# A change to a kernel

A Trainium2 kernel in Tile. Each change is traced through the code before it is run; then its result is given, and at the end why.

## The inputs

From the reference program:

~~~python
D_MODEL = 1024
BATCH = 1
SEQ = 1024
DEPTH = 1
DEC_BATCH = 8
DEC_SEQ = 16
PAST_LEN = 1024
CHUNK = 64
Q_BLOCK = 128
HG_HEADS = 4
HG_DK = 128
HG_DV = 128
MLA_HEADS = 4
MLA_NOPE = 128
MLA_ROPE = 64
MLA_V = 128
Q_LORA = 384
KV_LORA = 256
ROPE_THETA = 10000.0
MLA_SCALE = (MLA_NOPE + MLA_ROPE) ** -0.5
MIX_WIDTH = HG_HEADS * HG_DV + MLA_HEADS * MLA_V
IN_WIDTH = 2 * HG_HEADS * HG_DK + 2 * HG_HEADS * HG_DV + Q_LORA + KV_LORA + MLA_ROPE
D_FF = 2816
CONV_W = 3
EPS = 1e-6
kernel_name = 'hymba_hgrn2_mla_convglu_adaln_stream_step'
_drawn_inputs = setup_inputs
def setup_inputs(seed: int = 0) -> dict:
    key = jax.random.key(seed)
    ks = jax.random.split(key, 26)
    D = D_MODEL
    L = DEPTH
    def nrm(k, shape, scale):
        return jax.random.normal(k, shape, jnp.float32) * scale
    return {
        'x_prompt': nrm(ks[0], (BATCH, SEQ, D), 1.0),
        'x_sample': nrm(ks[1], (DEC_BATCH, DEC_SEQ, D), 1.0),
        'c_prompt': nrm(ks[2], (BATCH, D), 1.0),
        'c_sample': nrm(ks[3], (DEC_BATCH, D), 1.0),
        'cache_kv_latent': nrm(ks[4], (L, DEC_BATCH, PAST_LEN, KV_LORA), 1.0),
        'cache_k_rope': nrm(ks[5], (L, DEC_BATCH, PAST_LEN, MLA_ROPE), 1.0),
        'state_hgrn': nrm(ks[6], (L, DEC_BATCH, HG_HEADS, HG_DK, HG_DV), 0.5),
        'state_ffn_conv': nrm(ks[7], (L, DEC_BATCH, CONV_W - 1, D_FF), 1.0),
        'w_ada': nrm(ks[8], (L, D, 6 * D), 0.5 * D ** -0.5),
        'b_ada': nrm(ks[9], (L, 6 * D), 0.01),
        'norm_mix_gain': 1.0 + nrm(ks[10], (L, D), 0.02),
        'w_in': nrm(ks[11], (L, D, IN_WIDTH), D ** -0.5),
        'hg_lb_logits': nrm(ks[12], (L + 1, HG_HEADS * HG_DK), 0.1),
        'hg_norm_gain': 1.0 + nrm(ks[13], (L, HG_DV), 0.02),
        'mla_q_norm_gain': 1.0 + nrm(ks[14], (L, Q_LORA), 0.02),
        'mla_kv_norm_gain': 1.0 + nrm(ks[15], (L, KV_LORA), 0.02),
        'w_uq': nrm(ks[16], (L, Q_LORA, MLA_HEADS * (MLA_NOPE + MLA_ROPE)), Q_LORA ** -0.5),
        'w_uk': nrm(ks[17], (L, KV_LORA, MLA_HEADS, MLA_NOPE), KV_LORA ** -0.5),
        'w_uv': nrm(ks[18], (L, KV_LORA, MLA_HEADS, MLA_V), KV_LORA ** -0.5),
        'w_out': nrm(ks[19], (L, MIX_WIDTH, D), MIX_WIDTH ** -0.5),
        'norm_ffn_gain': 1.0 + nrm(ks[20], (L, D), 0.02),
        'w_up': nrm(ks[21], (L, D, 2 * D_FF), D ** -0.5),
        'conv_w': nrm(ks[22], (L, CONV_W, D_FF), CONV_W ** -0.5),
        'conv_b': nrm(ks[23], (L, D_FF), 0.01),
        'w_down': nrm(ks[24], (L, D_FF, D), D_FF ** -0.5),
        'final_norm_gain': 1.0 + nrm(ks[25], (D,), 0.02),
    }
def setup_inputs(seed=0):
    import zlib
    import numpy as np
    out = dict(_drawn_inputs(seed))
    spreads = {}
    factors = {'cache_kv_latent': 5.074,
     'cache_k_rope': 8.0,
     'norm_mix_gain': 2.996,
     'hg_norm_gain': 8.0,
     'mla_q_norm_gain': 8.0,
     'mla_kv_norm_gain': 3.011,
     'w_uq': 2.827,
     'w_uk': 3.138,
     'norm_ffn_gain': 8.876,
     'conv_b': 37.322,
     'final_norm_gain': 7.757}
    for name, (base, spread) in spreads.items():
        noise = np.random.default_rng([zlib.crc32(name.encode()), seed]).standard_normal(out[name].shape)
        drawn = base * np.exp(spread * noise) if base else spread * noise
        out[name] = __import__('jax').numpy.asarray(drawn.astype(out[name].dtype))
    for name, factor in factors.items():
        out[name] = (out[name] * factor).astype(out[name].dtype)
    return out
~~~

## The kernel

This version passes the check below. Parts that the changes do not touch are left out, as marked.

~~~python
import math
from contextlib import ExitStack
import numpy as np
import concourse.bacc as bacc
import concourse.bass as bass
import concourse.tile as tile
from concourse import mybir
from concourse.bass_utils import run_bass_kernel_spmd
F32 = mybir.dt.float32
F32R = mybir.dt.float32r
U8 = mybir.dt.uint8
AF = mybir.ActivationFunctionType
ALU = mybir.AluOpType
AX = mybir.AxisListType
P = 128
DM = 1024
SEQ = 1024
NB = 8
DS = 16
NSMP = NB * DS
T = SEQ + NSMP
PAST = 1024
HH = 4
QL = 384
KVL = 256
ROPE = 64
DFF = 2816
NFF = DFF // P
EPS = 1e-6
SCALE = (128 + 64) ** -0.5
HSCALE = 128 ** -0.5
KT = DM // P
TG = 384
NTG = 3
NT = T // P
EXT = 2 + SEQ + NB * (DS + 2)
CV = EXT - 2
NEG = -3.0e38
SH1, SC1, G1, SH2, SC2, G2 = range(6)
ADA_BLOCKS = (
# ... lines 41 to 45 left out
V_BADA = 0
V_GMIX = 48
V_GFFN = 56
V_GFIN = 64
V_QG = 72
V_KVG = 75
V_HGG = 77
V_LB = 78
V_CW = 86
V_CB = 152
NV = 174
LEVELS = (0, 1, 2, 4, 8, 16)
def _masks():
# ... lines 59 to 61 left out
    for i, h in enumerate(LEVELS):
        if h == 0:
            ok = s[:, None] == t[None, :]
        else:
            ok = (
                (s[:, None] // (2 * h) == t[None, :] // (2 * h))
# ... lines 68 to 70 left out
        m[:, i] = ok
    return m
def _rope_tables():
    half = ROPE // 2
    inv = (10000.0 ** (-np.arange(half) / half)).astype(np.float32)
    pos = np.concatenate([np.arange(SEQ), np.tile(PAST + np.arange(DS), NB)]).astype(np.float32)
    ang = (pos[None, :] * inv[:, None]).astype(np.float32)
    cos = np.cos(ang.astype(np.float64)).astype(np.float32)
    sin = np.sin(ang.astype(np.float64)).astype(np.float32)
    return np.tile(cos, (4, 1)), np.concatenate([-sin, sin, -sin, sin], 0)
def layout(i):
# ... lines 82 to 95 left out
    def unit(a):
        return a.reshape(a.shape[0] // P, P, a.shape[1]).transpose(1, 0, 2)
    def cols(a, o, n=P):
        return unit(a[:, o:o + n])
    kp = w[:, 2688:2752]
    r["w_in"] = c(np.stack(
        [cols(w, o + P * h) for h in range(HH) for o in (512, 1536, 0)]
        + [cols(w, 2048 + P * j) for j in range(5)]
        + [unit(np.concatenate([kp, kp], 1))]
    ))
    r["w_hi"] = c(np.stack([cols(w, 1024 + 256 * p, 256) for p in range(2)]))
# ... lines 107 to 110 left out
    ))
    r["w_uk"] = c(unit(g["w_uk"][0].reshape(KVL, HH * P)))
    r["w_uv"] = c(unit(g["w_uv"][0].reshape(KVL, HH * P)))
    r["w_ukT"] = c(g["w_uk"][0].transpose(2, 1, 0))
    lat = g["cache_kv_latent"][0]
    r["lat"] = c(lat.reshape(NB, 8, P, KVL).transpose(0, 2, 1, 3))
# ... lines 117 to 119 left out
    r["st_c"] = c(g["state_ffn_conv"][0].reshape(NB, 2, NFF, P).transpose(3, 2, 0, 1))
    wo = g["w_out"][0]
    r["w_out"] = c(np.stack([cols(wo, P * d) for d in range(KT)]))
    wu = g["w_up"][0]
    r["w_up"] = c(np.stack([np.stack([cols(wu, P * j), cols(wu, DFF + P * j)]) for j in range(NFF)]))
    r["w_down"] = c(g["w_down"][0].reshape(NFF, P, DM))
    def ch(a):
        return a.reshape(-1, P).T
    r["vecs"] = c(np.concatenate([
        ch(g["b_ada"][0]), ch(g["norm_mix_gain"][0]), ch(g["norm_ffn_gain"][0]),
# ... lines 130 to 139 left out
    co, si = _rope_tables()
    r["rope"] = c(np.stack([co, si]))
    return r
OUTS = {
    "y": (KT, P, T),
# ... lines 145 to 150 left out
def unlayout(o):
# ... lines 152 to 155 left out
    c = np.ascontiguousarray
    return (
        c(y[:SEQ]).reshape(1, SEQ, DM),
        c(y[SEQ:]).reshape(NB, DS, DM),
# ... lines 160 to 168 left out
class Layer:
    def __init__(self, tc, I, O, ctx):
        self.tc, self.nc, self.I, self.O = tc, tc.nc, I, O
        e = ctx.enter_context
        self.cp = e(tc.tile_pool(name="cp", bufs=1))
        self.wp = e(tc.tile_pool(name="wp", bufs=1))
        self.up = e(tc.tile_pool(name="up", bufs=1))
        self.pp = e(tc.tile_pool(name="pp", bufs=1, space=bass.MemoryType.PSUM))
        self.dp = e(tc.tile_pool(name="dp", bufs=1, space=bass.MemoryType.DRAM))
        self.n = 0
        self.lab = "k"
        self.bg, self.slow = [], []
    def name(self, s):
        self.n += 1
        import sys
        f = sys._getframe(2).f_code.co_name
        return f"{f}_{s}{self.n}"
    def u(self, shape=(P, T), dt=F32, s="u"):
        return self.up.tile(list(shape), dt, tag="u", bufs=24, name=self.name(s))
    def b(self, shape=(P, T), dt=F32, s="b"):
        return self.up.tile(list(shape), dt, tag="b", bufs=12, name=self.name(s))
    def s(self, shape, dt=F32):
        return self.up.tile(list(shape), dt, tag="s", bufs=5, name=self.name("s"))
    def t(self, n=1, k="t"):
        return self.up.tile([P, n], F32, tag="t", bufs=12, name=self.name(k))
    def ps(self, tag="mm"):
        return self.pp.tile([P, 512], F32, tag=tag, bufs=4, name=self.name(tag))
    def const(self, shape, dt=F32):
        return self.cp.tile(list(shape), dt, name=self.name("c"))
    def step(self, n):
        for _ in range(n):
            self.advance(self.bg)
        for _ in range(2):
            self.advance(self.slow)
    def advance(self, gens):
        for g in list(gens):
            if next(g, self) is self:
                gens.remove(g)
    def drain(self, gens=None):
        while gens or (gens is None and self.bg):
            self.advance(gens or self.bg)
    def wload(self, src, shape, eng=None):
        nc = self.nc
        raw, hi, lo = self.w(shape), self.w(shape, F32R), self.w(shape, F32R)
        nc.sync.dma_start(raw, src)
        nc.scalar.copy(hi, raw)
        (eng or nc.gpsimd).tensor_sub(lo, raw, hi.bitcast(F32))
        return hi, lo
    def w(self, shape, dt=F32):
        return self.wp.tile(list(shape), dt, tag="w", bufs=7, name=self.name("w"))
    def split(self, hi, lo, raw):
        self.nc.scalar.copy(hi, raw)
        self.nc.vector.tensor_sub(lo, raw, hi.bitcast(F32))
    def mm3(self, out, w, x, start, stop):
        mm = self.nc.tensor.matmul
        mm(out, lhsT=w[0], rhs=x[0], start=start, stop=False)
        mm(out, lhsT=w[0], rhs=x[1], start=False, stop=False)
        mm(out, lhsT=w[1], rhs=x[0], start=False, stop=stop)
    def rstd(self, r, v, l):
        nc = self.nc
        nc.scalar.activation(l, v, AF.Ln)
        nc.scalar.activation(r, l, AF.Exp, scale=-0.5)
        nc.vector.tensor_mul(l, r, r)
        nc.vector.scalar_tensor_tensor(l, v, -0.5, l, op0=ALU.mult, op1=ALU.mult)
        nc.vector.scalar_tensor_tensor(r, l, 1.5, r, op0=ALU.add, op1=ALU.mult)
    def ms(self, v, sq, n, tag="bg"):
        nc = self.nc
        w = sq.shape[-1]
        for o in range(0, w, 512):
            m = min(512, w - o)
            p = self.ps(tag)
            nc.tensor.matmul(p[:, :m], lhsT=self.ones, rhs=sq[:, o:o + m], start=True, stop=True)
            nc.vector.tensor_scalar(v[:, o:o + m], p[:, :m], 1.0 / n, EPS, op0=ALU.mult, op1=ALU.add)
    def explog(self):
        self.tc.keep_in_program_order(self.nc.scalar.preload_act_table_set("natural_log_exp_and_others"))
    def constants(self):
        nc, I = self.nc, self.I
# ... lines 246 to 252 left out
        ct = self.s([P, KT, 32])
        nc.sync.dma_start(ct, I["c"])
        nc.sync.dma_start(self.vec, I["vecs"])
        nc.sync.dma_start(cst, I["cst"])
        mf = self.s([P, len(LEVELS), 32])
        nc.sync.dma_start(mf, I["msk"])
        nc.vector.tensor_copy(self.msk, mf)
        sg = self.s([P, KT, 32])
# ... lines 261 to 263 left out
        V = self.vec
# ... lines 265 to 278 left out
        nc.vector.tensor_scalar(self.omlb, self.lb, -1.0, 1.0, op0=ALU.mult, op1=ALU.add)
    def ada_load(self, b, new=None):
        w = [(new or self.u)([P, 4, 256], s="wa") for _ in range(2)]
        for i in range(2):
            self.nc.sync.dma_start(w[i], self.I["w_ada"][b, :, 4 * i:4 * i + 4])
        return w
    def ada(self, b, w):
        nc = self.nc
        part = self.ps("bg")
# ... lines 288 to 296 left out
        res = self.ps("bg")
        for j in range(2):
            nc.tensor.matmul(res[:, 9 * j:9 * j + 9], lhsT=sb[:, P * j:P * j + P], rhs=self.sel, start=True, stop=True)
        for j, (m, i) in enumerate(ADA_BLOCKS[b]):
# ... lines 301 to 303 left out
            if m in (SC1, SC2):
                g = (V_GMIX if m == SC1 else V_GFFN) + i
                nc.vector.tensor_scalar(o, r, bias, self.vec[:, g:g + 1], op0=ALU.add, op1=ALU.mult)
            else:
                nc.vector.tensor_scalar_add(o, r, bias)
        yield
    def ada_rest(self):
        for b in range(8, 24):
            w = self.ada_load(b, self.b)
            yield
            yield from self.ada(b, w)
    def smod(self, m, i):
        return self.mod[:, m, i, 1:9].unsqueeze(2).to_broadcast([P, NB, DS])
    def modulate(self, t, kt, sc, sh, lo, hi):
        nc = self.nc
        n = min(hi, SEQ)
        if n > lo:
            nc.scalar.activation(t[:, lo:n], t[:, lo:n], AF.Identity, bias=self.mod[:, sh, kt, 0:1], scale=self.mod[:, sc, kt, 0:1])
        if hi > SEQ:
            v = t[:, SEQ:T].rearrange("p (b t) -> p b t", t=DS)
            nc.vector.tensor_mul(v, v, self.smod(sc, kt))
            nc.vector.tensor_add(v, v, self.smod(sh, kt))
    def front(self):
        nc, I = self.nc, self.I
        self.lab = "fr"
        cs = [slice(TG * g, TG * g + TG) for g in range(NTG)]
        xs = [self.b(s="x") for _ in range(KT)]
        acc, v, r = self.b(), self.b(), self.b()
        def load(g):
            for kt in range(KT):
                nc.sync.dma_start(xs[kt][:, cs[g]], I["x"][kt, :, cs[g]])
        def stats(g):
            for kt in range(KT):
                self.sumsq(acc[:, cs[g]], xs[kt][:, cs[g]], kt == 0, nc.vector)
            self.ms(v[:, cs[g]], acc[:, cs[g]], DM, "mm")
            self.rstd(r[:, cs[g]], v[:, cs[g]], acc[:, cs[g]])
# ... lines 340 to 347 left out
        banks = [self.ps("mm") for _ in range(4)] + [self.ps("bg") for _ in range(2)]
        def prep(kt, g):
            x = xs[kt]
            nc.gpsimd.tensor_mul(x[:, cs[g]], x[:, cs[g]], r[:, cs[g]])
            self.modulate(x, kt, SC1, SH1, TG * g, TG * g + TG)
            self.split(h[kt][0][:, cs[g]], h[kt][1][:, cs[g]], x[:, cs[g]])
        def mult(kt, g):
            for i in range(2):
                self.mm3(banks[3 * i + g][:, :TG], (ws[i][0][:, kt], ws[i][1][:, kt]), (h[kt][0][:, cs[g]], h[kt][1][:, cs[g]]), kt == 0, kt == KT - 1)
# ... lines 357 to 381 left out
        return outs
    def unit(self, j, scale=None, steps=3, new=None):
        nc = self.nc
        w = self.wload(self.I["w_in"][j], [P, KT, P])
# ... lines 386 to 414 left out
    def hgrn(self, hd, hf, hg, hq, v):
        nc, I = self.nc, self.I
# ... lines 417 to 431 left out
        A = self.s([P, NT, 32])
        AF_ = self.b([P, NT, P], s="AF")
        nc.gpsimd.memset(AF_, 0.0)
        for li, h in enumerate(LEVELS + (32,)):
# ... lines 436 to 438 left out
            else:
                X = self.b(s="X")
                def vw(a, i):
                    return a[:, :ns].rearrange("p (n two h) -> p n two h", two=2, h=h)[:, :, i]
# ... lines 443 to 452 left out
                ts = vw(Pa, 1)[:, :, h - 1:h].to_broadcast([P, n, h])
                nc.gpsimd.tensor_add(vw(Sa, 0), vw(Sa, 0), ts)
                nc.vector.tensor_add(vw(Pa, 1), vw(Pa, 1), tf)
                xl = xr = X
            yield
            pb = self.ps("bg")
# ... lines 459 to 473 left out
            if h == 0:
                nc.vector.tensor_mul(A, pv, mb)
            else:
                nc.vector.copy_predicated(A[:, :nt], mb, pv)
            yield
        for c in range(0, P, 32):
            nc.vector.tensor_copy(AF_[c:c + 32, :, c:c + 32], A[c:c + 32])
        X = self.b([P, 8, 2, 64], s="X")
        def half(a, i):
            return a[:, :SEQ].rearrange("p (j c t) -> p j c t", c=2, t=64)[:, :, i]
        nc.scalar.activation(X[:, :, 0], half(Sa, 0), AF.Exp)
        nc.scalar.activation(X[:, :, 1], half(Pa, 1), AF.Exp)
# ... lines 486 to 494 left out
        pb = self.ps("bg")
# ... lines 496 to 498 left out
        yield
        nc.gpsimd.tensor_mul(Sa, Sa, k)
        nc.vector.tensor_mul(hq, hq, Pa)
        kn = self.b([P, NT, P], s="kn")
        for o in range(0, NT, 4):
            m = min(4, NT - o)
            pb = self.ps("bg")
# ... lines 506 to 509 left out
        S = self.b([P, 8, P], s="S")
        for o in range(0, 8, 4):
            pb = self.ps("bg")
            for j in range(o, o + 4):
                nc.tensor.matmul(pb[:, P * (j - o):P * (j - o) + P], lhsT=kn[:, j], rhs=v[:, j], start=True, stop=True)
            for j in range(o, o + 4):
                u = pb[:, P * (j - o):P * (j - o) + P]
                if j == 0:
                    nc.vector.tensor_copy(S[:, 0], u)
                else:
                    nc.vector.scalar_tensor_tensor(S[:, j], S[:, j - 1], Pa[:, P * j + P - 1:P * j + P], u, op0=ALU.mult, op1=ALU.add)
            yield
        nc.scalar.dma_start(self.O["sp_o"][hd], S[:, 7])
        vb = self.b([P, NB, P], s="vb")
        nc.gpsimd.tensor_mul(vb, v[:, 8:9].to_broadcast([P, NB, P]), self.bmask.unsqueeze(2).to_broadcast([P, NB, P]))
        sn = self.b([P, NB, P], s="sn")
        dec = Pa[:, SEQ:].rearrange("p (b t) -> p b t", t=DS)[:, :, DS - 1:DS].to_broadcast([P, NB, P])
        nc.gpsimd.tensor_mul(sn, s0, dec)
        for o in range(0, NB, 4):
            pb = self.ps("bg")
# ... lines 530 to 536 left out
            pb = self.ps("bg")
# ... lines 538 to 551 left out
        vv, r = self.b(s="vv"), self.b(s="r")
        self.ms(vv, sq, P)
        yield
        self.rstd(r, vv, sq)
        nc.gpsimd.tensor_mul(gate, gate, ot)
        nc.vector.tensor_mul(ot, gate, r)
        nc.scalar.dma_start(self.mix[hd], ot)
        yield
    def phase_b(self):
        self.mix = [self.dp.tile([P, T], F32, name=self.name("mix")) for _ in range(8)]
        first = self.front()
        vs = [None] * HH
        for hd in range(HH):
            if hd == 0:
                hf, hg = first
            else:
                hf, hg = self.unit(3 * hd), self.unit(3 * hd + 1)
            hq = self.unit(3 * hd + 2, HSCALE)
            if hd % 2 == 0:
                vs[hd], vs[hd + 1] = self.vpair(hd // 2)
            self.drain()
            self.bg.append(self.hgrn(hd, hf, hg, hq, vs[hd]))
            if hd == 0:
                self.slow.append(self.ada_rest())
    def normed(self, tiles, g, n):
        nc, V = self.nc, self.vec
        acc, sq = self.b(s="acc"), self.b(s="sq")
        nc.scalar.activation(acc, tiles[0], AF.Square)
        for t in tiles[1:]:
            nc.scalar.activation(sq, t, AF.Square)
            nc.vector.tensor_add(acc, acc, sq)
        yield
        v, r = self.b(s="v"), sq
        self.ms(v, acc, n)
        yield
        self.rstd(r, v, acc)
        yield
        for i, t in enumerate(tiles):
            nc.vector.scalar_tensor_tensor(t, t, V[:, g + i:g + i + 1], r, op0=ALU.mult, op1=ALU.mult)
    def rope(self, t):
        nc = self.nc
        q = self.b(s="rq")
        for i in range(4):
            d, e = 32 * i, 32 * (i ^ 1)
            nc.sync.dma_start(q[d:d + 32], t[e:e + 32])
        yield
        nc.gpsimd.tensor_mul(t, t, self.cos)
        nc.vector.tensor_mul(q, q, self.sin)
        nc.vector.tensor_add(t, t, q)
        yield
    def latent_q(self, cq):
        yield from self.normed(cq, V_QG, QL)
        for t in cq:
            hi, lo = self.u(dt=F32R, s="cqh"), self.u(dt=F32R, s="cql")
            self.split(hi, lo, t)
            self.cqs.append((hi, lo))
            yield
    def latent_kv(self, lat):
        nc = self.nc
        yield from self.normed(lat, V_KVG, KVL)
        for j, t in enumerate(lat):
            nc.scalar.dma_start(self.O["lat_o"][j], t)
            hi, lo = self.b([P, SEQ], F32R, s="lh"), self.b([P, SEQ], F32R, s="ll")
            self.split(hi, lo, t[:, :SEQ])
            nc.gpsimd.tensor_copy(self.lat_s[:, j], t[:, SEQ:])
            self.lats.append((hi, lo))
            yield
    def rope_k(self, kp):
        nc = self.nc
        yield from self.rope(kp)
        nc.scalar.dma_start(self.O["kpe_o"], kp[:ROPE])
        self.kph, self.kpl = self.b([P, SEQ], F32R, s="kh"), self.b([P, SEQ], F32R, s="kl")
        self.split(self.kph, self.kpl, kp[:, :SEQ])
        nc.gpsimd.tensor_copy(self.kp_s, kp[:, SEQ:])
        yield
    def rope_q(self, h, rr):
        nc = self.nc
        yield from self.rope(rr)
        a, b = self.u([P, SEQ], F32R, s="qs"), self.u([P, SEQ], F32R, s="qs")
        nc.scalar.copy(a[:64], rr[:64, :SEQ])
        nc.vector.tensor_sub(a[64:], rr[:64, :SEQ], a[:64].bitcast(F32))
        nc.scalar.copy(b[64:], rr[64:, :SEQ])
        nc.vector.tensor_sub(b[:64], rr[64:, :SEQ], b[64:].bitcast(F32))
        self.qs[h], self.qs[h + 1] = a, b
        for j in range(2):
            src = rr[64 * j:64 * j + 64, SEQ:].rearrange("p (b t) -> p b t", t=DS)
            for d in range(2):
                nc.vector.tensor_copy(self.qp_s[64 * d:64 * d + 64, :, h + j], src)
        yield
    def mla_in(self):
        nc, I, V = self.nc, self.I, self.vec
        cq = [self.unit(12 + j, steps=4) for j in range(3)]
        kp = self.unit(17, steps=4)
        self.drain()
        self.smp = self.b([P, 7, P], s="smp")
        self.lat_s, self.kp_s, self.qn_s = self.smp[:, :2], self.smp[:, 2], self.smp[:, 3:]
        self.cqs, self.lats = [], []
        self.cos, self.sin = self.b(s="cos"), self.b(s="sin")
        nc.sync.dma_start(self.cos, I["rope"][0])
        nc.sync.dma_start(self.sin, I["rope"][1])
        self.bg.append(self.latent_q(cq))
        lat = [self.unit(15, steps=2, new=self.b)]
        self.drain()
        self.bg.append(self.rope_k(kp))
        lat.append(self.unit(16, steps=2, new=self.b))
        self.drain()
        self.bg.append(self.latent_kv(lat))
        self.q, self.qs = [None] * HH, [None] * HH
        self.qp_s = self.b([P, NB, HH, DS], s="qps")
        order = (4, 0, 1, 5, 2, 3)
        wq = {}
        for n, u in enumerate(order):
            if n % 2 == 0:
                pr = order[n:n + 2]
                raw, hi, lo = self.w([P, 2, 3, P]), self.w([P, 2, 3, P], F32R), self.w([P, 2, 3, P], F32R)
                for i, j in enumerate(pr):
                    nc.sync.dma_start(raw[:, i], I["w_uq"][:, j])
                self.split(hi, lo, raw)
                for i, j in enumerate(pr):
                    wq[j] = (hi[:, i], lo[:, i])
            w = wq[u]
            if u < 4:
                hi, lo = self.u([P, SEQ], F32R, s="qh"), self.u([P, SEQ], F32R, s="ql")
                self.q[u] = (hi, lo)
            else:
                raw = self.u(s="qr")
            for g in range(NTG):
                c = slice(TG * g, TG * g + TG)
                p = self.ps()
                for k in range(3):
                    self.mm3(p[:, :TG], (w[0][:, k], w[1][:, k]), (self.cqs[k][0][:, c], self.cqs[k][1][:, c]), k == 0, k == 2)
                if u >= 4:
                    nc.scalar.copy(raw[:, c], p[:, :TG])
                else:
                    m = min(TG, SEQ - TG * g)
                    c = slice(TG * g, TG * g + m)
                    nc.scalar.copy(hi[:, c], p[:, :m])
                    nc.vector.tensor_sub(lo[:, c], p[:, :m], hi[:, c].bitcast(F32))
                    if m < TG:
                        nc.scalar.copy(self.qn_s[:, u], p[:, m:TG])
                self.step(1)
            if u >= 4:
                self.bg.append(self.rope_q(2 * (u - 4), raw))
        self.drain()
    def keys(self, pr):
        nc = self.nc
        K = []
        for h in (2 * pr, 2 * pr + 1):
            hi, lo = self.u([P, SEQ], F32R, s="Kh"), self.u([P, SEQ], F32R, s="Kl")
            for o in (0, 512):
                p = self.ps()
                for c in range(2):
                    w = [a[:, c, P * h:P * h + P] for a in self.wuk]
                    self.mm3(p, w, [a[:, o:o + 512] for a in self.lats[c]], c == 0, c == 1)
                nc.scalar.copy(hi[:, o:o + 512], p)
                nc.vector.tensor_sub(lo[:, o:o + 512], p, hi[:, o:o + 512].bitcast(F32))
            K.append((hi, lo))
        V = []
        for q in range(2):
            hi, lo = self.u([P, 4, 256], F32R, s="Vh"), self.u([P, 4, 256], F32R, s="Vl")
            for j in range(4):
                p = self.ps()
                o = 512 * q + P * j
                for c in range(2):
                    w = [a[:, c, 256 * pr:256 * pr + 256] for a in self.wuv]
                    self.mm3(p[:, :256], [a[:, o:o + P] for a in self.lats[c]], w, c == 0, c == 1)
                nc.scalar.copy(hi[:, j], p[:, :256])
                nc.vector.tensor_sub(lo[:, j], p[:, :256], hi[:, j].bitcast(F32))
            V.append((hi, lo))
        return K, V
    def softmax(self, pieces):
        nc = self.nc
        mx = []
        for p, _ in pieces:
            m = self.t()
            nc.vector.tensor_reduce(m, p, axis=AX.X, op=ALU.max)
            mx.append(m)
        m = mx[0]
        for o in mx[1:]:
# ... lines 731 to 733 left out
        for p, d in pieces:
            l = self.t()
            nc.scalar.activation(d, p, AF.Exp, bias=m, accum_out=l)
            ls.append(l)
        l = ls[0]
        for o in ls[1:]:
            nc.vector.tensor_add(l, l, o)
        nc.vector.reciprocal(l, l)
        return l
    def scores(self, h, pj, K):
        nc, mm = self.nc, self.nc.tensor.matmul
# ... lines 745 to 748 left out
        for i in (2 * pj, 2 * pj + 1):
# ... lines 750 to 755 left out
            for b in range(nch):
# ... lines 757 to 762 left out
                mm(p, lhsT=qs[r0:r0 + 64, c], rhs=self.kpl[r0:r0 + 64, k], start=False, stop=True)
                pieces.append((p, pt[:, k]))
            nc.vector.memset(pieces[-1][0][:64, w - 64:], NEG)
            l = self.softmax(pieces)
            nc.vector.tensor_scalar_mul(pt[:, :n], pt[:, :n], l)
            Ps.append(pt)
        return Ps
    def values(self, h, pj, Ps, V):
        nc = self.nc
        po = self.ps("bg")
        nk = 2 * pj + 2
        Ts = []
        for k in range(0, nk, 2):
            pb = self.ps("bg")
            last = k == nk - 2
            w = 384 if last else 512
            nc.tensor.transpose(pb[:, 0:128], Ps[0][:, P * k:P * k + P], self.ident)
            nc.tensor.transpose(pb[:, 128:256], Ps[1][:, P * k:P * k + P], self.ident)
            if not last:
                nc.tensor.transpose(pb[:, 256:384], Ps[0][:, P * k + P:P * k + 256], self.ident)
            nc.tensor.transpose(pb[:, w - 128:w], Ps[1][:, P * k + P:P * k + 256], self.ident)
            t = self.b([P, 2, 512], F32R, s="T")
            nc.scalar.copy(t[:, 0, :w], pb[:, :w])
            nc.vector.tensor_sub(t[:, 1, :w], pb[:, :w], t[:, 0, :w].bitcast(F32))
            Ts.append(t)
        for k in range(nk):
            vv = [a[:, k % 4, P * (h % 2):P * (h % 2) + P] for a in V[k // 4]]
            t = Ts[k // 2]
            if k == nk - 1:
                self.mm3(po[:, 128:256], vv, (t[:, 0, 256:384], t[:, 1, 256:384]), False, True)
            else:
                c = slice(256 * (k % 2), 256 * (k % 2) + 256)
                self.mm3(po[:, :256], vv, (t[:, 0, c], t[:, 1, c]), k == 0, False)
        o = self.s([P, 256])
        nc.scalar.copy(o, po[:, :256])
        nc.scalar.dma_start(self.mix[4 + h][:, 256 * pj:256 * pj + 256], o)
    def sample_mla(self):
        nc, I, mm = self.nc, self.I, self.nc.tensor.matmul
        wk = self.b([P, HH, KVL], s="wkT")
        nc.sync.dma_start(wk, I["w_ukT"])
        ql = self.b([P, 2, NB, HH, DS], s="qlat")
        for c in range(2):
            p = self.ps("bg")
# ... lines 806 to 810 left out
        p = self.ps("bg")
# ... lines 812 to 815 left out
        for pr in range(NB // 2):
            bs = (2 * pr, 2 * pr + 1)
            lT, ln_ = [], []
            kp = self.u([P, PAST], s="kp")
            nc.sync.dma_start(kp, I["kpeT"][pr])
            for b in bs:
                a = [self.u([P, PAST], s="lT") for _ in range(2)]
                for c in range(2):
                    nc.sync.dma_start(a[c], I["latT"][b, :, c])
                lT.append(a)
            for b in bs:
                a = [self.u([P, 4, KVL], s="ln") for _ in range(2)]
                for c in range(2):
                    nc.sync.dma_start(a[c], I["lat"][b, :, 4 * c:4 * c + 4])
                ln_.append(a)
            pt = self.b([P, T], s="Ps")
            nc.gpsimd.memset(pt[:, PAST:], 0.0)
            def score(d, o, w):
                for j, b in enumerate(bs):
                    r = slice(64 * j, 64 * j + 64)
                    if o < PAST:
                        sl = slice(o, o + w)
                        k = [lT[j][c][:, sl] for c in range(2)] + [kp[r, sl]]
                    else:
                        sl = slice(DS * b, DS * b + DS)
                        k = [self.lat_s[:, c, sl] for c in range(2)] + [self.kp_s[r, sl]]
                    for c in range(2):
                        mm(d[r, :w], lhsT=ql[:, c, b], rhs=k[c], start=c == 0, stop=False, tile_position=(0, 64 * j))
                    mm(d[r, :w], lhsT=self.qp_s[r, b], rhs=k[2], start=False, stop=True, tile_position=(64 * j, 64 * j))
            new = self.s([P, DS])
            pb = self.ps("bg")
            score(pb, PAST, DS)
            nc.scalar.copy(new, pb[:, :DS])
            ps = []
            for o in (0, 512):
                ps.append(self.ps("bg"))
                score(ps[-1], o, 512)
                yield
            mx = [self.t() for _ in range(3)]
            for o, a in enumerate((ps[0], ps[1], new)):
                nc.vector.tensor_reduce(mx[o], a, axis=AX.X, op=ALU.max)
            nc.vector.tensor_max(mx[0], mx[0], mx[1])
# ... lines 858 to 862 left out
            for j, b in enumerate(bs):
                r = slice(64 * j, 64 * j + 64)
                nc.scalar.activation(pt[r, PAST + DS * b:PAST + DS * b + DS], new[r], AF.Exp, bias=mx[0][r], accum_out=ls[2][r])
            nc.vector.tensor_add(ls[0], ls[0], ls[1])
            nc.vector.tensor_add(ls[0], ls[0], ls[2])
# ... lines 868 to 870 left out
            PT = self.u([P, NT, P], s="PT")
            for o in range(0, NT, 4):
                m = min(4, NT - o)
                pb = self.ps("bg")
# ... lines 875 to 878 left out
            po = self.ps("bg")
            for k in range(NT):
                for j in range(2):
                    rhs = ln if k == 8 else ln_[j][k // 4][:, k % 4]
                    mm(po[64 * j:64 * j + 64, :KVL], lhsT=PT[:, k, 64 * j:64 * j + 64], rhs=rhs, start=k == 0, stop=k == NT - 1, tile_position=(0, 64 * j))
            ol = self.s([P, KVL])
            nc.scalar.copy(ol, po[:, :KVL])
            yield
            pb = self.ps("bg")
# ... lines 888 to 892 left out
            yield
        wv = self.u([P, 2, 512], s="wv")
        nc.sync.dma_start(wv, I["w_uv"])
        pb = self.ps("bg")
        for h in range(HH):
            for c in range(2):
                mm(pb[:, P * h:P * h + P], lhsT=wv[:, c, P * h:P * h + P], rhs=ql[:, c, :, h], start=c == 0, stop=c == 1)
        os_ = self.u([P, HH, P], s="os")
        nc.scalar.copy(os_, pb.rearrange("p (h t) -> p h t", t=P))
        for h in range(HH):
            nc.scalar.dma_start(self.mix[4 + h][:, SEQ:], os_[:, h])
        yield
    def phase_c(self):
        nc = self.nc
        self.mla_in()
        self.wuk, self.wuv = [], []
        for a, n in ((self.wuk, "w_uk"), (self.wuv, "w_uv")):
            raw, hi, lo = self.w([P, 2, 512]), self.u([P, 2, 512], F32R), self.u([P, 2, 512], F32R)
            nc.sync.dma_start(raw, self.I[n])
            self.split(hi, lo, raw)
            a += [hi, lo]
        pend = None
        for pr in range(2):
            K, V = self.keys(pr)
            if pr == 1:
                self.bg.append(self.sample_mla())
            for i in range(2):
                h = 2 * pr + i
                for pj in range(4):
                    Ps = self.scores(h, pj, K[i])
                    if pend:
                        self.values(*pend)
                    pend = (h, pj, Ps, V)
                    self.step(1)
        self.values(*pend)
    def mixed(self, g):
        nc = self.nc
        ms = []
        for k in range(0, KT, 3):
            n = min(3, KT - k)
            raw, hi, lo = self.u([P, 3, TG], s="mr"), self.u([P, 3, TG], F32R, s="mh"), self.u([P, 3, TG], F32R, s="ml")
            for i in range(n):
                nc.sync.dma_start(raw[:, i], self.mix[k + i][:, TG * g:TG * g + TG])
            self.split(hi[:, :n], lo[:, :n], raw[:, :n])
            ms += [(hi[:, i], lo[:, i]) for i in range(n)]
        return ms
    def proj_out(self, g, ms):
        nc = self.nc
        c = slice(TG * g, TG * g + TG)
        acc = self.s([P, TG])
        for d in range(KT):
            w = self.wload(self.I["w_out"][d], [P, KT, P])
            p = self.ps()
            for k in range(KT):
                self.mm3(p[:, :TG], (w[0][:, k], w[1][:, k]), ms[k], k == 0, k == KT - 1)
            self.residual(self.x2[d], p, d, g, G1)
            self.sumsq(acc, self.x2[d][:, c], d == 0)
            self.step(1)
        return acc
    def sumsq(self, acc, x, first, eng=None):
        nc = self.nc
        eng = eng or nc.gpsimd
        if first:
            nc.scalar.activation(acc, x, AF.Square)
        else:
            sq = self.s([P, TG])
            nc.scalar.activation(sq, x, AF.Square)
            eng.tensor_add(acc, acc, sq)
    def norm2(self, g, acc):
        nc = self.nc
        c = slice(TG * g, TG * g + TG)
        r, v = self.s([P, TG]), self.s([P, TG])
        self.ms(v, acc, DM)
        self.rstd(r, v, acc)
        for d in range(KT):
            t = self.u([P, T], s="t")
            nc.vector.tensor_mul(t[:, c], self.x2[d][:, c], r)
            self.modulate(t, d, SC2, SH2, TG * g, TG * g + TG)
            self.split(self.h2[d][0][:, c], self.h2[d][1][:, c], t[:, c])
    def phase_d(self):
        nc, I = self.nc, self.I
        self.x2 = [self.b(s="x2") for _ in range(KT)]
        for d in range(KT):
            nc.sync.dma_start(self.x2[d], I["x"][d])
        accs = [self.proj_out(g, self.mixed(g)) for g in range(2)]
        self.drain()
        ms = self.mixed(2)
        self.h2 = [(self.u(dt=F32R, s="h2h"), self.u(dt=F32R, s="h2l")) for _ in range(KT)]
        for g in range(2):
            self.norm2(g, accs[g])
        self.norm2(2, self.proj_out(2, ms))
    def residual(self, x2, p, d, g, m):
        nc = self.nc
        lo = TG * g
        hi = min(lo + TG, SEQ)
        nc.vector.scalar_tensor_tensor(x2[:, lo:hi], p[:, :hi - lo], self.mod[:, m, d, 0:1], x2[:, lo:hi], op0=ALU.mult, op1=ALU.add)
        if hi - lo < TG:
            t = self.s([P, P])
            nc.vector.tensor_mul(t.rearrange("p (b t) -> p b t", t=DS), p[:, hi - lo:TG].rearrange("p (b t) -> p b t", t=DS), self.smod(m, d))
            nc.vector.tensor_add(x2[:, SEQ:], x2[:, SEQ:], t)
    def ffn(self):
        nc, I, V = self.nc, self.I, self.vec
        sin, sout = self.s([P, NFF, NB, 2]), self.s([P, NFF, 9, 2])
        nc.sync.dma_start(sin, I["st_c"])
        GR = 2
        for q in range(0, NFF, GR):
            gs = []
            ext, cv, wa, wv, gt, pv = {}, {}, {}, {}, {}, {}
            def up_a(j, gg):
                if j not in ext:
                    ext[j] = self.b([P, EXT], s="ext")
                    wa[j] = self.wload(I["w_up"][j, 0], [P, KT, P])
                    nc.gpsimd.memset(ext[j][:, :2], 0.0)
                    nc.gpsimd.tensor_copy(self.seqs(ext[j], 2)[:, :, :2], sin[:, j])
                for g in gg:
                    p = self.ps()
                    self.gemm(p, wa[j], g)
                    lo, hi = TG * g, min(TG * g + TG, SEQ)
                    nc.scalar.copy(ext[j][:, 2 + lo:2 + hi], p[:, :hi - lo])
                    if hi - lo < TG:
                        nc.scalar.copy(self.seqs(ext[j], 2)[:, :, 2:], p[:, hi - lo:TG].rearrange("p (b t) -> p b t", t=DS))
            def conv(j):
                e = ext[j]
                nc.gpsimd.tensor_copy(sout[:, j, :8], e[:, SEQ:SEQ + 18 * 8].rearrange("p (n c) -> p n c", c=18)[:, :, :2])
                nc.gpsimd.tensor_copy(sout[:, j, 8], e[:, EXT - 2:])
                c = cv[j] = self.b([P, EXT], s="cv")
                w = [V[:, V_CW + NFF * i + j:V_CW + NFF * i + j + 1] for i in range(3)]
                nc.vector.tensor_scalar(c[:, :CV], e[:, :CV], w[0], V[:, V_CB + j:V_CB + j + 1], op0=ALU.mult, op1=ALU.add)
                for i in (1, 2):
                    nc.vector.scalar_tensor_tensor(c[:, :CV], e[:, i:i + CV], w[i], c[:, :CV], op0=ALU.mult, op1=ALU.add)
                nc.scalar.activation(c[:, :CV], c[:, :CV], AF.Gelu)
            def up_v(j, gg):
                if j not in wv:
                    wv[j] = self.wload(I["w_up"][j, 1], [P, KT, P])
                for g in gg:
                    pv[j, g] = self.ps()
                    self.gemm(pv[j, g], wv[j], g)
            def gate(j):
                t = self.b(s="g")
                c = cv[j]
                for g in range(NTG):
                    p = pv[j, g]
                    lo, hi = TG * g, min(TG * g + TG, SEQ)
                    nc.vector.tensor_mul(t[:, lo:hi], c[:, lo:hi], p[:, :hi - lo])
                    if hi - lo < TG:
                        nc.vector.tensor_mul(
                            t[:, SEQ:].rearrange("p (b t) -> p b t", t=DS),
                            self.seqs(c, 2)[:, :, :DS], p[:, hi - lo:TG].rearrange("p (b t) -> p b t", t=DS))
                gh, gl = self.u(dt=F32R, s="gh"), self.u(dt=F32R, s="gl")
                self.split(gh, gl, t)
                gs.append((gh, gl))
            js = range(q, q + GR)
            if q == 0:
                for j in js:
                    up_a(j, (0, 1))
                up_v(0, (0, 1))
                for j in js:
                    up_a(j, (2,))
                    conv(j)
                up_v(0, (2,))
                gate(0)
                up_v(1, (0, 1, 2))
                gate(1)
            else:
                for j in js:
                    up_a(j, (0, 1, 2))
                    conv(j)
                    up_v(j, (0, 1, 2))
                    gate(j)
            ws = [self.wload(I["w_down"][j], [P, DM]) for j in js]
            end = q + GR == NFF
            order = [(d, g) for g in range(NTG) for d in range(KT)] if end else [(d, g) for d in range(KT) for g in range(NTG)]
            for d, g in order:
                c = slice(TG * g, TG * g + TG)
                p = self.ps("bg")
                for i in range(GR):
                    self.mm3(p[:, :TG], [a[:, P * d:P * d + P] for a in ws[i]], [a[:, c] for a in gs[i]], i == 0, i == GR - 1)
                self.residual(self.x2[d], p, d, g, G2)
                if end:
                    if d == 0:
                        acc = self.s([P, TG])
                    self.sumsq(acc, self.x2[d][:, c], d == 0)
                    if d == KT - 1:
                        self.final(g, acc)
        nc.scalar.dma_start(self.O["cv_o"], sout)
    def seqs(self, a, o):
        return a[:, SEQ + o:SEQ + o + NB * (DS + 2)].rearrange("p (b t) -> p b t", t=DS + 2)
    def gemm(self, p, w, g):
        c = slice(TG * g, TG * g + TG)
        for k in range(KT):
            self.mm3(p[:, :TG], (w[0][:, k], w[1][:, k]), [a[:, c] for a in self.h2[k]], k == 0, k == KT - 1)
    def final(self, g, acc):
        nc = self.nc
        c = slice(TG * g, TG * g + TG)
        v, r = self.s([P, TG]), self.s([P, TG])
        self.ms(v, acc, DM, "mm")
        self.rstd(r, v, acc)
        for d in range(KT):
            y = self.u([P, TG], s="y")
            gain = self.vec[:, V_GFIN + d:V_GFIN + d + 1]
            if d % 3 == 2:
                nc.gpsimd.tensor_mul(y, self.x2[d][:, c], r)
                nc.scalar.mul(y, y, gain)
            else:
                nc.vector.scalar_tensor_tensor(y, self.x2[d][:, c], gain, r, op0=ALU.mult, op1=ALU.mult)
            nc.sync.dma_start(self.O["y"][d, :, c], y)
def body(tc, I, O):
    with ExitStack() as ctx:
        L = Layer(tc, I, O, ctx)
        L.constants()
        L.phase_b()
        L.phase_c()
        L.phase_d()
        L.ffn()
def kernel(**inputs):
    arrays = layout(inputs)
    nc = bacc.Bacc("TRN2", target_bir_lowering=False, num_devices=1)
    I = {k: nc.dram_tensor(f"in_{k}", a.shape, mybir.dt.from_np(a.dtype), kind="ExternalInput").ap() for k, a in arrays.items()}
    O = {k: nc.dram_tensor(f"out_{k}", list(s), F32, kind="ExternalOutput").ap() for k, s in OUTS.items()}
    with tile.TileContext(nc) as tc:
        body(tc, I, O)
    r = run_bass_kernel_spmd(nc, [{f"in_{k}": a for k, a in arrays.items()}], core_ids=[0])
    return unlayout({k: r.results[0][f"out_{k}"] for k in OUTS})
~~~

## The check

Each version is built for the chip and then run in the instruction-level simulator with its race detector on. The run must end, and the outputs must be finite and agree with the reference within bounds. A version can fail by a data race, a semaphore race, a deadlock, NaN or inf, wrong values, a read of memory that it has not written, or a refusal by the build. The simulator fills memory that was never written with NaN and refuses most reads of bytes that still belong to an earlier tile. Tile gives a tile its slot at its first write; tiles of one tag take their slots in the order in which the code first writes them, while other ready work may be reordered; a deadlock over slots is found when the kernel is built. The race detector takes semaphore waits and drains, with what follows from them, as order. Queue order serves between TensorE's matmuls and transposes, except in the row-tile case below; on another engine it does not order a compute instruction's write after an earlier compute instruction's read, whatever the distance. It also counts as data races, when nothing orders them, two engines on one PSUM bank and 32-partition quadrant, reads included; two matmuls from different row tiles of one tiling mode into one bank and quadrant; and two Pool instructions in which different Q7 cores both read or both write the same 16 partitions, the cores being counted from each operand's start partition. A wait on an engine's compute instruction covers its earlier compute instructions. Most reads of SBUF or PSUM bytes last written under another tensor's name are refused, padding included.

## Change 1, to the kernel above

~~~diff
--- before.py
+++ after.py
@@ -588,9 +588,9 @@
         yield
         for i, t in enumerate(tiles):
             nc.vector.scalar_tensor_tensor(t, t, V[:, g + i:g + i + 1], r, op0=ALU.mult, op1=ALU.mult)
-    def rope(self, t):
-        nc = self.nc
-        q = self.b(s="rq")
+    def rope(self, t, new):
+        nc = self.nc
+        q = new(s="rq")
         for i in range(4):
             d, e = 32 * i, 32 * (i ^ 1)
             nc.sync.dma_start(q[d:d + 32], t[e:e + 32])
@@ -618,7 +618,7 @@
             yield
     def rope_k(self, kp):
         nc = self.nc
-        yield from self.rope(kp)
+        yield from self.rope(kp, self.b)
         nc.scalar.dma_start(self.O["kpe_o"], kp[:ROPE])
         self.kph, self.kpl = self.b([P, SEQ], F32R, s="kh"), self.b([P, SEQ], F32R, s="kl")
         self.split(self.kph, self.kpl, kp[:, :SEQ])
@@ -626,7 +626,7 @@
         yield
     def rope_q(self, h, rr):
         nc = self.nc
-        yield from self.rope(rr)
+        yield from self.rope(rr, self.u)
         a, b = self.u([P, SEQ], F32R, s="qs"), self.u([P, SEQ], F32R, s="qs")
         nc.scalar.copy(a[:64], rr[:64, :SEQ])
         nc.vector.tensor_sub(a[64:], rr[:64, :SEQ], a[:64].bitcast(F32))
@@ -669,6 +669,13 @@
                 self.split(hi, lo, raw)
                 for i, j in enumerate(pr):
                     wq[j] = (hi[:, i], lo[:, i])
+            if n == 3:
+                self.wuk, self.wuv = [], []
+                for a, m in ((self.wuk, "w_uk"), (self.wuv, "w_uv")):
+                    raw, hi, lo = self.w([P, 2, 512]), self.u([P, 2, 512], F32R), self.u([P, 2, 512], F32R)
+                    nc.sync.dma_start(raw, self.I[m])
+                    self.split(hi, lo, raw)
+                    a += [hi, lo]
             w = wq[u]
             if u < 4:
                 hi, lo = self.u([P, SEQ], F32R, s="qh"), self.u([P, SEQ], F32R, s="ql")
@@ -905,12 +912,6 @@
     def phase_c(self):
         nc = self.nc
         self.mla_in()
-        self.wuk, self.wuv = [], []
-        for a, n in ((self.wuk, "w_uk"), (self.wuv, "w_uv")):
-            raw, hi, lo = self.w([P, 2, 512]), self.u([P, 2, 512], F32R), self.u([P, 2, 512], F32R)
-            nc.sync.dma_start(raw, self.I[n])
-            self.split(hi, lo, raw)
-            a += [hi, lo]
         pend = None
         for pr in range(2):
             K, V = self.keys(pr)
@@ -923,7 +924,7 @@
                     if pend:
                         self.values(*pend)
                     pend = (h, pj, Ps, V)
-                    self.step(1)
+                    self.step(2)
         self.values(*pend)
     def mixed(self, g):
         nc = self.nc
@@ -941,13 +942,13 @@
         c = slice(TG * g, TG * g + TG)
         acc = self.s([P, TG])
         for d in range(KT):
-            w = self.wload(self.I["w_out"][d], [P, KT, P])
+            w = self.wload(self.I["w_out"][d], [P, KT, P], nc.vector)
             p = self.ps()
             for k in range(KT):
                 self.mm3(p[:, :TG], (w[0][:, k], w[1][:, k]), ms[k], k == 0, k == KT - 1)
             self.residual(self.x2[d], p, d, g, G1)
-            self.sumsq(acc, self.x2[d][:, c], d == 0)
-            self.step(1)
+            self.sumsq(acc, self.x2[d][:, c], d == 0, nc.vector)
+            self.step(2)
         return acc
     def sumsq(self, acc, x, first, eng=None):
         nc = self.nc
@@ -963,8 +964,12 @@
         c = slice(TG * g, TG * g + TG)
         r, v = self.s([P, TG]), self.s([P, TG])
         self.ms(v, acc, DM)
+        yield
         self.rstd(r, v, acc)
+        yield
         for d in range(KT):
+            if d % 2 == 1:
+                yield
             t = self.u([P, T], s="t")
             nc.vector.tensor_mul(t[:, c], self.x2[d][:, c], r)
             self.modulate(t, d, SC2, SH2, TG * g, TG * g + TG)
@@ -979,8 +984,10 @@
         ms = self.mixed(2)
         self.h2 = [(self.u(dt=F32R, s="h2h"), self.u(dt=F32R, s="h2l")) for _ in range(KT)]
         for g in range(2):
-            self.norm2(g, accs[g])
-        self.norm2(2, self.proj_out(2, ms))
+            self.bg.append(self.norm2(g, accs[g]))
+        acc = self.proj_out(2, ms)
+        self.drain()
+        self.bg.append(self.norm2(2, acc))
     def residual(self, x2, p, d, g, m):
         nc = self.nc
         lo = TG * g
@@ -1007,6 +1014,7 @@
                 for g in gg:
                     p = self.ps()
                     self.gemm(p, wa[j], g)
+                    self.step(2)
                     lo, hi = TG * g, min(TG * g + TG, SEQ)
                     nc.scalar.copy(ext[j][:, 2 + lo:2 + hi], p[:, :hi - lo])
                     if hi - lo < TG:
@@ -1046,6 +1054,7 @@
                 for j in js:
                     up_a(j, (0, 1))
                 up_v(0, (0, 1))
+                self.drain()
                 for j in js:
                     up_a(j, (2,))
                     conv(j)
@@ -1071,9 +1080,12 @@
                 if end:
                     if d == 0:
                         acc = self.s([P, TG])
-                    self.sumsq(acc, self.x2[d][:, c], d == 0)
+                    self.sumsq(acc, self.x2[d][:, c], d == 0, nc.vector if g == NTG - 1 else nc.gpsimd)
                     if d == KT - 1:
-                        self.final(g, acc)
+                        self.bg.append(self.final(g, acc))
+                    elif d > 2:
+                        self.step(1)
+        self.drain()
         nc.scalar.dma_start(self.O["cv_o"], sout)
     def seqs(self, a, o):
         return a[:, SEQ + o:SEQ + o + NB * (DS + 2)].rearrange("p (b t) -> p b t", t=DS + 2)
@@ -1086,7 +1098,9 @@
         c = slice(TG * g, TG * g + TG)
         v, r = self.s([P, TG]), self.s([P, TG])
         self.ms(v, acc, DM, "mm")
+        yield
         self.rstd(r, v, acc)
+        yield
         for d in range(KT):
             y = self.u([P, TG], s="y")
             gain = self.vec[:, V_GFIN + d:V_GFIN + d + 1]
@@ -1096,6 +1110,7 @@
             else:
                 nc.vector.scalar_tensor_tensor(y, self.x2[d][:, c], gain, r, op0=ALU.mult, op1=ALU.mult)
             nc.sync.dma_start(self.O["y"][d, :, c], y)
+        yield
 def body(tc, I, O):
     with ExitStack() as ctx:
         L = Layer(tc, I, O, ctx)
~~~

### Trace

1. The hunks, in order.
- `rope(t, new)`: `q` comes from `new`; tag "b" for `rope_k`, tag "u" (24 slots) for `rope_q`.
- `mla_in`, `n == 3`: the `w_uk`/`w_uv` load moves here: two "w" tiles bound to the name `raw`, four "u" tiles.
- `phase_c`: the old load is removed; `step(1)` becomes `step(2)`.
- `proj_out`: the `wload` subtraction and the `sumsq` addition go to VectorE; `step(2)`.
- `norm2` becomes a generator; tags "s" (5 slots), "u", PSUM "bg".
- `phase_d`: `norm2(0)` and `norm2(1)` run behind `proj_out(2)`; `norm2(2)` is queued.
- `ffn`: `step(2)` in `up_a`, `drain()` before group 2, `final` queued, engine choice for `sumsq`, last `drain()`.
- `final` becomes a generator; tags "s", "u", PSUM "mm".

2. Names in the inserted block. `order = (4, 0, 1, 5, 2, 3)`, so `n == 3` is `u = 5`. The block rebinds `raw`, `hi`, `lo`, `m`. After it, `raw = self.u(s="qr")` rebinds `raw` for `u >= 4`, `hi`/`lo` are unused for `u = 5`, and `m` is reassigned before its use at `n = 4`. `wq[5]` holds slices taken at `n = 2`. `wuk` and `wuv` are fully written by `split` before `keys(0)` reads them. Tag "w": the `n = 0` trio is dead, the `n = 2` trio plus two raws make 5 of 7.

3. Tag "u" in `mla_in`: does the peak pass 24? `unit` is partly left out; the `cq` and `kp` tiles have no printed reader after the drains. At `n = 4`, `g = 0`: `cqs` 6, `q[0]`, `q[1]` 4, `qs[0]`, `qs[1]` 2, `wuk`/`wuv` 4, `qr` 1, `q[2]` 2, then `rq` 1: 20. At `g = 1` the rope arithmetic ends the reads of `rq`: 19. At `g = 2` `a`, `b` arrive and `qr` dies: 21, then 20. `q[3]` gives 22. The peak of 22 from `n == 4` on fits. `rq` is written by four DMAs covering partitions 0 to 127 before `tensor_mul(q, q, self.sin)`.

4. Tag "u" in `phase_c` with `step(2)`. The middle of `sample_mla` and of `scores` is left out. `keys(1)` is unchanged: at most 12 + 4 + 8 + 8 by allocation, reduced by head 0 and 1 tiles already read; from printed lines `q[2..3]` 4, `qs[2..3]` 2, weights 4, old `V` 4, new 8 make 22. During `pr == 1`, weights are dead: `q` 4, `qs` 2, `K` 4, `V` 4 give 14; old `V` dies at `values(1, 3)`, issued before the first `step`. The sample adds `kp` 1, `lT` 4, `ln` 4, `PT` 1: 24 at most, exactly the limit, and `lT`, `kp` have their last reads in `score`, before `PT` is written. Faster stepping keeps the order inside the generator, so in the code one pair's tiles are read before the next pair's loads. The count holds.

5. Engines in `proj_out`. `tensor_sub(lo, raw, hi.bitcast(F32))` on VectorE has two SBUF inputs starting at partition 0 and an F32R output, the form of `split`. `tensor_add(acc, acc, sq)` follows `residual` on VectorE; different tiles, and Tile supplies the waits on ScalarE's `sq`. No PSUM operand is added.

6. Tag "s" in `phase_d`, group 2. Entering: `accs[0]`, `accs[1]` live (2). Trip `d = 0` of `proj_out(2)`: `residual` writes `t = self.s([P, P])` (3) since `hi - lo = 256 < 384`, and reads it at once; `sumsq` writes `acc` (acc2). Steady: acc0, acc1, acc2 = 3.
`step(2)`, first advance: `norm2(0)` runs `ms`, writes v0 (4); `norm2(1)` writes v1 (5). `r` tiles have no slot yet, because a slot comes at the first write.
Second advance: `norm2(0)` runs `rstd(r, v, acc)`: `activation(l, v, AF.Ln)` rewrites acc0, then `activation(r, l, AF.Exp, scale=-0.5)` is the first write of r0, a sixth tile.

7. Can one of the five holders release before r0 is written?
- acc0: the Exp that writes r0 reads it, and the following lines rewrite it from `r`. Held.
- v0: read by `scalar_tensor_tensor(l, v, -0.5, l, ...)`, after `tensor_mul(l, r, r)`, which needs r0. Held.
- acc1 and v1: their last accesses in `rstd` of `norm2(1)` need r1; r1 is first written after r0 in code order, and first writes of a tag keep that order. Held.
- acc2: accumulates through `d = 7`; trip `d = 1` calls `sq = self.s([P, TG])`, first written after r0 in code, so it cannot come earlier. Held.
The residual `t` is written before v0 and v1 and is released, which is what lets v1 take the fifth slot. Could v1 be delayed so that r0 takes that slot? The code writes v1 before r0, so no. `self.s` has `bufs=5`. r0 waits for a slot that only instructions dependent on r0 can free. In the passing version the live set was acc0, acc1, v0, r0 = 4, and acc2 came after both norms.

8. Is `step` certain to reach both generators? `self.drain()` empties `bg` before `mixed(2)`; both generators are appended; `advance` calls `next` on each in `list(gens)`. Two advances per `step(2)` give exactly the sequence of step 6. Any "s" tile held from left-out code would only raise the count.

9. Tag "u" in the same stretch. `ms` of group 2 holds 6 tiles (hi, lo of three chunks) until `d = 7`. At `d = 1` the two advances write `t` and `h2[0]`, then `h2[1]`, `h2[2]`; by `d = 3` all 16 `h2` tiles are live. 6 + 16 + one transient `t` = 23 of 24: fits.

10. `ffn`, first group. `sin` (1), acc2, v2, r2 make 4; `sout` is first written in `conv`, after the new `drain()`. `gemm` for groups 0 and 1 reads columns 0 to 767 of `h2`, written before the `phase_d` drain; group 2 columns are read after `self.drain()`. PSUM "mm": `pv[0,0]`, `pv[0,1]` held, `ms` uses "bg". No fault here.

11. `ffn`, last group. `sout` lives to the end (1), `sin` is dead after `up_a(21)`. For `g = 1`: acc(0), acc(1), `sout` = 3; `d = 3` step writes v (4); `d = 4` `sq` transient (5), then r (5); fits. `d = 5` runs the `y` loop. For `g = 2` the residual `t` is read before `sq` is written, so the count is again 5 at most. The last `drain()` finishes `final(2)`, so all `y` columns are stored.

12. Weighing. Steps 2 to 5 and 9 to 11 close, some with tight counts. Steps 6 to 8 give a six-tile demand on the five slots of tag "s", with every holder dependent on the waiting write, on every schedule. A slot deadlock is found at build, before any simulation. The forecast is a deadlock at the first write of `r` in `norm2(0)`.

Verdict before the run: it deadlocks (chance of passing: 4 in 100).

### Result

The version deadlocked.

~~~text
DeadlockException: Deadlock detected!
Tile norm2_s1189_7658 (needed by I-7669, InstActivation from kernel.py::230) is waiting for a slot of tag 's' of pool 'up' (bufs=5); all of that tag's slots are held by norm2_s1190_7659, norm2_s1193_7664, proj_out_s1032_6833, proj_out_s1118_7303, proj_out_s1183_7621.
Tile proj_out_mm1238_7916 (needed by I-7917, InstMatmult from kernel.py::224) is waiting for a slot of tag 'mm' of pool 'pp' (bufs=4); all of that tag's slots are held by proj_out_mm1198_7684, proj_out_mm1210_7752, proj_out_mm1224_7830, proj_out_mm1232_7878.
Tile wload_w1257_8029 (needed by I-8032, InstTensorCopy from kernel.py::214) is waiting for a slot of tag 'w' of pool 'wp' (bufs=7); all of that tag's slots are held by wload_w1236_7911, wload_w1237_7912, wload_w1242_7949, wload_w1243_7950, wload_w1248_7987, wload_w1249_7988, wload_w1256_8028.
If the tiles on a line above must be live at the same time, raise bufs= for their tag or give some of them another tag.
  line 1127, in kernel: with tile.TileContext(nc) as tc:
~~~

## Trying a fix

Steps 6 and 7: norm2_s1189 is r0, waiting behind v0 (s1190), v1 (s1193), acc0 (s1032), acc1 (s1118) and acc2 (s1183), with bufs=5. The mm and w waits follow. Chaining the two norms in one generator removes v1 without more space.

~~~diff
--- before.py
+++ after.py
@@ -984,6 +984,5 @@
         ms = self.mixed(2)
         self.h2 = [(self.u(dt=F32R, s="h2h"), self.u(dt=F32R, s="h2l")) for _ in range(KT)]
-        for g in range(2):
-            self.bg.append(self.norm2(g, accs[g]))
+        self.bg.append(n for g in range(2) for n in self.norm2(g, accs[g]))
         acc = self.proj_out(2, ms)
         self.drain()
~~~

acc0, acc1, acc2, v0 and r0 make exactly five; rstd then frees acc0 and v0 before the next residual tile needs a slot. norm2(1) starts after norm2(0) and needs four plus one transient. The chain takes 13 advances of the 16 in proj_out(2). Tag u stays at 23. Later queued norms and final fit by recount, but the deadlock may have hidden a fault in ffn. Chance of passing: 86 in 100.

The patched version passed the check.

The run confirms that five slots of tag "s" hold the chained norms and that no later queued generator fails the check; the patched version was not run on a chip. The patch cures the fault for the check, since the two `v` tiles are no longer both live ahead of the first `r`. It gives up the side-by-side advance of the two norms; both stay behind `proj_out(2)`. Giving some of the tiles another tag, as the message proposes, was not tried.

## Why change 1 failed

The rule is Tile's: a tile takes its slot at its first write, and tiles of one tag are first written in code order. A slot that only a later first write can free is therefore lost to the earlier one. It comes from `tag="s", bufs=5` and from `advance`, which moves each queued generator once. Before the change the norms of groups 0 and 1 ran serially before `proj_out(2)`, holding four.

On a chip. The build stops while the instructions are being ordered, so no program exists and nothing reaches a chip.

The trace in hindsight. Steps 6 and 7 decided it. Steps 3 and 4 rested on left-out parts of `unit`, `scores` and `sample_mla`; the patched version keeps those hunks and passed, so their slots suffice, though the run does not confirm each count. The trace named no second fault, and the run showed none.

To carry over. When serial helpers become generators advanced side by side, list the live tiles of each small tag at every first write, in code order, including accumulators held across the stretch. If all `bufs` slots are held when another first write comes, check whether any holder can be released without the waiting write and without any later first write of that tag.
